# A change to a kernel

A Trainium2 kernel in raw Bass. Each change is traced through the code before it is run; then its result is given, and at the end why.

## The inputs

From the reference program:

~~~python
D_MODEL = 2048
BATCH = 1
SEQ = 256
DEPTH = 1
GRID_W = 64
CTX_LEN = 256
EPS = 1e-6
MLA_HEADS = 8
MLA_NOPE = 128
MLA_ROPE = 64
MLA_V = 128
MLA_Q_RANK = 512
MLA_KV_RANK = 512
MLA_SCALE = (MLA_NOPE + MLA_ROPE) ** -0.5
ROPE_BASE = 10000.0
NA_HEADS = 4
NA_HEAD_DIM = 128
NA_KH = 8
NA_KW = 16
NA_SCALE = NA_HEAD_DIM ** -0.5
FN_GROUPS = 4
FN_CH = 128
MLA_WIDTH = MLA_HEADS * MLA_V
NA_WIDTH = NA_HEADS * NA_HEAD_DIM
FN_WIDTH = FN_GROUPS * FN_CH
MIX_WIDTH = MLA_WIDTH + NA_WIDTH + FN_WIDTH
IN_SPLITS = (MLA_Q_RANK, MLA_KV_RANK, MLA_ROPE, NA_WIDTH, NA_WIDTH, NA_WIDTH, FN_WIDTH)
IN_COLS = sum(IN_SPLITS)
D_FF = 5632
CONV_W = 3
Q_BLOCK = 128
HEAD_DIM = 64
A_Q_HEADS = 16
A_KV_HEADS = 4
A_GROUP = A_Q_HEADS // A_KV_HEADS
WINDOW = 128
B_HEADS = 16
BLOCK = 128
D_FF_2 = ((8 * D_MODEL // 3 + 255) // 256) * 256
A_Q_W = A_Q_HEADS * HEAD_DIM
A_KV_W = A_KV_HEADS * HEAD_DIM
B_W = B_HEADS * HEAD_DIM
IN_WIDTH = sum(IN_SPLITS_2)
_drawn_inputs = setup_inputs
def setup_inputs(seed=0):
    out = dict(first_inputs(seed))
    for name, value in second_inputs(seed + 1).items():
        if name != "x":
            out[name + "_2"] = value
    return out
def setup_inputs(seed=0):
    import zlib
    import numpy as np
    out = dict(_drawn_inputs(seed))
    spreads = {}
    factors = {'g_attn': 7.577,
     'g_ffn': 3.292,
     'g_q': 8.0,
     'g_kv': 8.0,
     'na_rpb': 8.0,
     'conv_b': 4.058,
     'norm_mix_g_2': 5.144,
     'sink_logits_2': 17.777,
     'norm_ffn_g_2': 4.065,
     'norm_final_g_2': 7.653}
    for name, (base, spread) in spreads.items():
        noise = np.random.default_rng([zlib.crc32(name.encode()), seed]).standard_normal(out[name].shape)
        drawn = base * np.exp(spread * noise) if base else spread * noise
        out[name] = __import__('jax').numpy.asarray(drawn.astype(out[name].dtype))
    for name, factor in factors.items():
        out[name] = (out[name] * factor).astype(out[name].dtype)
    return out
~~~

## The kernel

This version passes the check below. Parts that the changes do not touch are left out, as marked.

~~~python
from contextlib import ExitStack
import numpy as np
import concourse.bass as bass
from concourse import mybir
F32 = mybir.dt.float32
F32R = mybir.dt.float32r
ALU = mybir.AluOpType
ACT = mybir.ActivationFunctionType
AX_X = mybir.AxisListType.X
P = 128
D = 2048
T = 256
KT = D // P
FF = 5632
FT = FF // P
R = 4
LEAD = R
CH = 1024
GW = 512
CPG = KT // 2
EPS = 1e-6
BIG = 1e30
MLA_H, NOPE, ROPE, VD, RANK = 8, 128, 64, 128, 512
RT = RANK // P
MLA_SCALE = (NOPE + ROPE) ** -0.5
NA_H, NA_ROWS, GRID_W, NA_KH, NA_KW = 4, 4, 64, 8, 16
NA_SCALE = 128 ** -0.5
FN_G = 4
HEADS = MLA_H + NA_H
# ... lines 30 to 47 left out
BASE = {}
N_CHUNKS = 0
for _s, _g, _n in STAGES:
    BASE[_s] = N_CHUNKS
    N_CHUNKS += _g * _n
N_EXTRA = 4 * D // GW * CPG
EXTRA = {}
# ... lines 55 to 58 left out
for _i in range(len(_pace) + 4):
    if _i >= 10 and _left:
        _spare += _pace[_i - 6] - 1
        _n = min(int(_spare), 3, _left)
        if _n:
            EXTRA[BASE["cq"] + _i] = _n
            _spare -= _n
            _left -= _n
# ... lines 67 to 85 stand in the diff
               ("out", 16), ("up", 88), ("down", 16), ("qa", 8), ("kva", 2), ("qkb", 16),
               ("gates", 32), ("bra", 16), ("brb", 16), ("out2", 16), ("up2", 88), ("down2", 16)):
    SUMS[_s] = N_SUMS
    N_SUMS += _n
# ... lines 90 to 96 left out
for _i, (_s, _n) in enumerate((("x", KT), ("ctx", KT), ("ckv", RT), ("cq", RT),
                               ("ffn", KT), ("fin", KT), ("mix2", KT), ("ffn2", KT), ("fin2", KT))):
    NORM[_s] = (_t, 0, _i, _n)
    _t += 0 if _s == "fin" else _n
def plus(base, it, per):
    return base if it is None else it * per + base
def host_tables():
# ... lines 104 to 132 left out
    col = np.arange(GRID_W)[None, :]
# ... lines 134 to 142 left out
def two_blocks(nc, xT, ctxT, vecs_d, w_mod, w_in, w_uq, w_ukv, rpb, w_fnet, w_out, w_up, w_down,
# ... lines 144 to 146 left out
    with ctx:
        def sem(name):
            return ctx.enter_context(nc.semaphore(name))
        top = [-(-nc.sbuf_base // 32) * 32]
        def place(name, shape, dt=F32, at=None):
            size = 4 * int(np.prod(shape[1:]))
            if at is None:
                at = top[0]
                top[0] += -(-size // 32) * 32
            assert at + size <= nc.sbuf_usable_end, (name, at + size - nc.sbuf_usable_end)
            return nc.alloc_sbuf_tensor_at(name, shape, dt, offset=at), at
        raw, _ = place("raw", [P, R, CH])
        hi, _ = place("hi", [P, R, CH], F32R)
        lo, _ = place("lo", [P, R, CH], F32R)
        x, _ = place("x", [P, KT, T])
        pair, _ = place("pair", [P, KT, 2, T], F32R)
        tmp, tmp_at = place("tmp", [P, 4, T])
        base, _ = place("base", [P, 2 * P + 2])
        ident, ones, pick = base[:, 0:P], base[:, P:2 * P], base[0:4, 2 * P:2 * P + 2]
        vecs, _ = place("vecs", [P, NV])
        mod, _ = place("mod", [P, 2, 6 * KT])
        csil, _ = place("csil", [P, KT, 2])
        csplit, _ = place("csplit", [P, KT, 4], F32R)
        gain, _ = place("gain", [P, 3, KT])
        std, _ = place("std", [P, T])
        rinv, _ = place("rinv", [P, 2, T])
        small, _ = place("small", [P, 8 * 24])
        rope, rope_at = place("rope", [P, 2 * T + P])
        cos, sin, rot = rope[:, 0:T], rope[:, T:2 * T], rope[:, 2 * T:2 * T + P]
        reg = top[0]
        K1 = 1024
        ctxpair, _ = place("ctxpair", [P, KT, 2, T], F32R, reg)
        cq, _ = place("cq", [P, RT, T], at=reg + 32 * K1)
        mrows, _ = place("mrows", [P, 2, GW], at=reg + 32 * K1)
        ckv, _ = place("ckv", [P, RT, 2, T], at=reg + 36 * K1)
        cqn, _ = place("cqn", [P, RT, 2, T], F32R, reg + 44 * K1)
        ckvn, _ = place("ckvn", [P, 2, RT, 2, T], F32R, reg + 52 * K1)
        kre, _ = place("kre", [P, 2, T], at=reg + 68 * K1)
        kro, _ = place("kro", [P, 2, T], at=reg + 70 * K1)
        qn, _ = place("qn", [P, NA_H, T], at=reg + 72 * K1)
        kn, _ = place("kn", [P, NA_H, 2, T], at=reg + 76 * K1)
        vn, _ = place("vn", [P, 4, GW], at=reg + 84 * K1)
        f_sb, _ = place("f_sb", [P, 2, GW], at=reg + 92 * K1)
        ctx_x, _ = place("ctx_x", [P, KT, T], at=reg + 76 * K1)
        dft, _ = place("dft", [P, 4 * T + 2 * P], at=reg)
        wfn, _ = place("wfn", [P, FN_G, P], at=reg + 5 * K1)
        uv, _ = place("uv", [P, FN_G, 2 * T], at=reg + 7 * K1)
        spec, _ = place("spec", [P, FN_G, T], at=reg + 15 * K1)
        knope, _ = place("knope", [P, MLA_H, 2, T], at=reg)
        v_sb, _ = place("v_sb", [P, 4, MLA_H * VD], at=reg + 16 * K1)
        qnope, _ = place("qnope", [P, MLA_H, T], at=reg + 32 * K1)
        qrope, _ = place("qrope", [P, MLA_H // 2, T], at=reg + 40 * K1)
# ... lines 199 to 205 stand in the diff
        gate, _ = place("gate", [P, 4, T], at=reg + 88 * K1)
        val, _ = place("val", [P, 4, T], at=reg + 92 * K1)
        qa, _ = place("qa", [P, PAIRS, T], at=reg)
        ka, _ = place("ka", [P, 2, T], at=reg + 8 * K1)
        va, _ = place("va", [P, 2, A_KV * HD], at=reg + 10 * K1)
        qkb, _ = place("qkb", [P, 2 * PAIRS, T], at=reg + 12 * K1)
        vb, _ = place("vb", [P, 2, B_H * HD], at=reg + 28 * K1)
        gates, _ = place("gates", [P, 2 * KT, T], at=reg + 36 * K1)
        W3 = 3 * P
        sa, _ = place("sa", [P, 2, 2, W3], at=reg + 68 * K1)
        saT, _ = place("saT", [P, 2, 2, W3], at=reg + 74 * K1)
        sp_, _ = place("sp_", [P, 2, 2, W3], at=reg + 80 * K1)
        zb, _ = place("zb", [P, 3, 2, W3], at=reg + 86 * K1)
        lnb, _ = place("lnb", [P, 2, W3], at=tmp_at)
        dist, _ = place("dist", [P, 2 * P], at=tmp_at + 3 * K1)
        stick, _ = place("stick", [P, 4 * P], at=rope_at)
        pair2, _ = place("pair2", [P, KT, 2, T], F32R, reg)
        ps = ctx.enter_context(nc.psum_tensor("ps", [P, 8, 512], F32))
        def vec(name, i=0, n=1, it=None, per=0):
            o = VEC[name][0] + i
            if it is None:
                return vecs[:, o:o + n]
            return vecs[:, bass.ds(it * per + o, n)]
        landed = [sem(f"landed{i}") for i in range(R)]
        s_x, s_ctx, s_vecs, s_tabs = sem("x_landed"), sem("ctx_landed"), sem("vecs_landed"), sem("tabs_landed")
# ... lines 231 to 236 stand in the diff
        sq_ready, sq_used, std_ready, rinv_ready = sem("sq_ready"), sem("sq_used"), sem("std_ready"), sem("rinv_ready")
        scaled, norm_hi, norm_lo = sem("scaled"), sem("norm_hi"), sem("norm_lo")
        zeroed = sem("zeroed")
        turned, rope_mul, roped = sem("turned"), sem("rope_mul"), sem("roped")
        uv_done, uv_copied, spec_done, spec_copied, fn_done = (sem("uv_done"), sem("uv_copied"), sem("spec_done"),
                                                              sem("spec_copied"), sem("fn_done"))
        o_hi, o_lo = sem("o_hi"), sem("o_lo")
        scores, biased, maxed, negmax = sem("scores"), sem("biased"), sem("maxed"), sem("negmax")
        exps, recips, probs = sem("exps"), sem("recips"), sem("probs")
        flipped, flips_copied, mixed = sem("flipped"), sem("flips_copied"), sem("mixed")
        bias_masked = sem("bias_masked")
        resid = sem("resid")
        centre, sides, silu_done, prod = sem("centre"), sem("sides"), sem("silu_done"), sem("prod")
        hid_hi, hid_lo = sem("hid_hi"), sem("hid_lo")
        tmp_read, qb_scaled, gated, merged = (sem("tmp_read"), sem("qb_scaled"),
                                                         sem("gated"), sem("merged"))
        m_hi, m_lo = sem("m_hi"), sem("m_lo")
        sw_scores, sw_biased, sw_max, sw_neg = sem("sw_scores"), sem("sw_biased"), sem("sw_max"), sem("sw_neg")
        sw_exps, sw_sum, sw_probs, sw_flip, sw_flipc = (sem("sw_exps"), sem("sw_sum"), sem("sw_probs"),
                                                       sem("sw_flip"), sem("sw_flipc"))
        sb_z, sb_zb, sb_ln, sb_sp, sb_suffix, sb_d, sb_a = (sem("sb_z"), sem("sb_zb"), sem("sb_ln"), sem("sb_sp"),
                                                           sem("sb_suffix"), sem("sb_d"), sem("sb_a"))
        sb_step = sem("sb_step")
        sq_piece, sq_added, sq_sum, mix_ms, x_between = (sem("sq_piece"), sem("sq_added"), sem("sq_sum"), sem("mix_ms"),
                                                         sem("x_between"))
# ... lines 262 to 267 stand in the diff
            prev = p - R
            if prev >= len(SEQ):
                e.wait_ge(lo_ready, plus(prev - N_EXTRA + 1, it, per))
            elif prev >= 0:
                kind, i = SEQ[prev]
# ... lines 273 to 279 stand in the diff
        def split_view(part, c, k, n):
            return part[:, c % R, 0:k * n].rearrange("p (k n) -> p k n", k=k)
        def pieces(c, *parts):
            r = raw[:, slot(c), :]
            ds = [p[:, c % R, :] for p in parts]
            if BASE["kr"] <= c < BASE["kr"] + 2:
                src = r[:, 0:CH // 2].rearrange("p (k n) -> p k n", n=ROPE)
                ds = [d.rearrange("p (k j n) -> p k j n", j=2, n=ROPE) for d in ds]
                return [[d[:, :, j] for d in ds] + [src] for j in range(2)]
            if BASE["uq"] <= c < BASE["ukv"]:
                n = 2 * 2 * (NOPE + ROPE)
                src = r[:, 0:n].rearrange("p (k m n) -> p k m n", k=2, m=2)
                ds = [d[:, 0:n].rearrange("p (k n) -> p k n", k=2) for d in ds]
                plain = [d[:, :, 0:2 * NOPE].rearrange("p k (m n) -> p k m n", m=2) for d in ds]
                rotary = [d[:, :, 2 * NOPE:].rearrange("p k (m n) -> p k m n", m=2) for d in ds]
                return [plain + [src[:, :, :, 0:NOPE]], rotary + [src[:, :, :, NOPE:]]]
            if BASE["qa"] <= c < BASE["kva"]:
                return [[d[:, k * GW:(k + 1) * GW].rearrange("p (i a d) -> p i a d", i=4, a=2) for d in ds]
                        + [r[:, k * GW:(k + 1) * GW].rearrange("p (a i d) -> p i a d", i=4, a=2)] for k in range(2)]
# ... lines 299 to 305 stand in the diff
                    m = e.activation(h, r, ACT.Copy)
                m.then_inc(hi_ready, 1)
        def split_lo(e, a, b, it=None, per=0):
            for c in range(a, min(b, N_CHUNKS)):
                e.wait_ge(hi_ready, plus(c + 1, it, per))
                for l, h, r in pieces(c, lo, hi):
                    m = e.tensor_tensor(l, r, h.bitcast(F32), ALU.subtract)
# ... lines 313 to 337 stand in the diff
            e.wait_ge(extra_used, 2 * CPG * b)
            for i in range(a, b):
                for m in range(4):
                    col = 4 * (i - a) + m
                    r = e.matmul(ps[:, bank, col:col + 1], late_acc(i)[:, m * P:(m + 1) * P], ones[:, 0:1],
                                 start=True, stop=True)
            r.then_inc(mod_sum, 1)
        def late_bias(e, n, a, b, bank):
            e.wait_ge(mod_sum, n)
            o = 2 * KT + 4 * a
            k = 4 * (b - a)
            e.tensor_tensor(mod[:, 0, o:o + k], ps[:, bank, 0:k], vec("b_mod", o, k), ALU.add).then_inc(late_mod, 1)
        def group(e, c0, n_chunks, kpc, w, jobs, it=None, per=0, need=None):
            for ch in range(n_chunks):
                c = c0 + ch
                e.wait_ge(lo_ready, plus(c + 1, it, per))
                for k in range(kpc):
                    kt = ch * kpc + k
                    if need is not None:
                        need(kt)
                    last = jobs(kt, split_view(hi, c, kpc, w)[:, k], split_view(lo, c, kpc, w)[:, k],
                                kt == 0, kt == n_chunks * kpc - 1)
                last.then_inc(weights_used, 1)
# ... lines 361 to 371 left out
            e.matmul(out, ahi, wlo, start=False, stop=False)
            return e.matmul(out, ahi, whi, start=False, stop=last)
        @block.sync
# ... lines 375 to 386 stand in the diff
                load(e, c, raw_view(c, 2, GW), wm[:, 2 * ch:2 * ch + 2, col:col + GW])
                if c == 6:
                    e.dma_start(x[:], xT.rearrange("(t p) n -> p t n", p=P)).then_inc(s_x, 16)
                if c == 22:
                    e.dma_start(ctx_x[:], ctxT.rearrange("(t p) n -> p t n", p=P)).then_inc(s_ctx, 16)
            def stream(w, stage, col, g=0, it=None, per=0, col_per=0, kts=2, n=GW, chunks=CPG):
                wv = w.rearrange("(t p) n -> p t n", p=P)
                for ch in range(chunks):
# ... lines 395 to 401 stand in the diff
                    stream(w_in, stage, col, kts=8, n=ROPE, chunks=2)
                else:
                    stream(w_in, stage, col)
            for g in range(4):
                stream(w_uq, "uq", g * 384, g, n=384, chunks=2)
            for g in range(4):
                stream(w_ukv, "ukv", g * GW, g, chunks=2)
# ... lines 409 to 417 stand in the diff
            ffn_stream(w_up, w_down, "up", "down")
            for g in range(2):
                stream(w_in2, "qa", g * GW, g)
            stream(w_in2, "kva", 1024)
            with e.Fori(0, 2) as j:
# ... lines 423 to 443 left out
        def _(e):
# ... lines 445 to 453 left out
            for r in range(NA_ROWS):
                a0 = NA_KH - 1 - r
                src = rpb[:, :, a0:a0 + NA_ROWS, :].rearrange("w h a c -> w h (a c)")
                e.dma_start(bias[(r % 2) * GRID_W:(r % 2 + 1) * GRID_W, :, r // 2, :], src).then_inc(s_bias, 16)
# ... lines 458 to 485 left out
        def square(e, n, src, scale=None):
# ... lines 487 to 490 left out
            else:
                e.activation(sq_slot[:, n % 2, 0], src[:, 0], ACT.Square, scale=scale[:, 0:1])
                e.activation(sq_slot[:, n % 2, 1], src[:, 1], ACT.Square, scale=scale[:, 1:2]).then_inc(sq_piece, 1)
        def add_square(e, n, acc, first, apart=1):
            e.wait_ge(sq_piece, n + 1)
            if first:
                e.tensor_copy(acc, sq_slot[:, n % 2]).then_inc(sq_added, 1)
# ... lines 498 to 512 left out
        def inv_rms(e, name, slot=0):
# ... lines 514 to 517 left out
        def norm_scale(e, name, t, src, g, slot=0, out=None):
# ... lines 519 to 560 left out
        SH1, SC1, GT1, SH2, SC2, GT2 = (KT * i for i in range(6))
        def modv(which, off, t, n=1):
# ... lines 563 to 576 left out
        def _(e):
# ... lines 578 to 612 left out
            e.wait_ge(sums_ready, SUMS["ckv"] + 8)
# ... lines 614 to 618 left out
            e.activation(rinv[:].rearrange("p s t -> p (s t)"), ps[:, STAT["ckv"], :], ACT.Sqrt, bias=vec("eps"),
                         scale=1.0 / RANK).then_inc(std_ready, 1)
# ... lines 621 to 641 left out
            for g in range(FN_G):
                e.wait_ge(fn_done, g + 1)
                e.activation(pair[:, HEADS + g, 0, :], ps[:, 4 + g, 0:T], ACT.Copy).then_inc(o_hi, 1)
# ... lines 645 to 650 left out
            for i in range(HEADS + 2):
# ... lines 652 to 660 left out
                if i < HEADS:
                    for t in range(2):
# ... lines 663 to 667 left out
                        e.activation(prob[:, i % 2, t, :], src, ACT.Exp, bias=small[:, 24 + n:25 + n],
                                     scale=MLA_SCALE if i < MLA_H else 1.0,
# ... lines 670 to 676 left out
                for i in range(2):
                    e.wait_ge(resid, RES["out"] + 4 * g + 2 * i + 2)
                    square(e, SQ["ffn"] + 2 * g + i, x[:, 4 * g + 2 * i:4 * g + 2 * i + 2, :])
            root(e, "ffn")
# ... lines 681 to 699 stand in the diff
                            e.activation(gate[:, m, :], tmp[:, m, :], ACT.Silu).then_inc(silu_done, 1)
                    for m in range(4):
# ... lines 702 to 715 stand in the diff
                    square(e, n + 2 * g + i, x[:, 4 * g + 2 * i:4 * g + 2 * i + 2, :])
            def down_splits(stage, norm):
                at = BASE[stage] + LEAD + CPG
                end = BASE[stage] + 4 * (FT // 2) + LEAD
                for g in range(4):
                    e_g = BASE[stage] + (g + 1) * (FT // 2) + LEAD
# ... lines 722 to 727 left out
                    for i in range(2):
                        e.wait_ge(resid, RES[stage] + 4 * g + 2 * i + 2)
# ... lines 730 to 736 left out
            e.activation(std[:], rinv[:, 1, :], ACT.Sqrt, bias=vec("eps")).then_inc(std_ready, 1)
            norm_hi_part(e, "mix2", SRC["mix2"][2])
            for g in range(2):
                for m in range(4):
                    e.wait_ge(sums_ready, SUMS["qa"] + 4 * g + m + 1)
                    e.activation(qa[:, 4 * g + m, :], tmp[:, m, :], ACT.Copy, scale=HD ** -0.5).then_inc(tmp_read, 1)
# ... lines 743 to 753 left out
            e.wait_ge(sums_ready, SUMS["qkb"] + 16)
            e.activation(qkb[:, 0:PAIRS, :], qkb[:, 0:PAIRS, :], ACT.Copy, scale=HD ** -0.5).then_inc(qb_scaled, 1)
# ... lines 756 to 762 left out
            with e.Fori(0, 4) as j:
                for g in range(2):
                    split_hi(e, b + g * CPG, b + (g + 1) * CPG, j, 2 * CPG)
                    for m in range(4):
                        e.wait_ge(sums_ready, plus(SUMS["gates"] + 4 * g + m + 1, j, 8))
                        e.activation(gates[:, bass.ds(j * 8 + 4 * g + m, 1), :].rearrange("p a t -> p (a t)"),
                                     tmp[:, m, :], ACT.Sigmoid).then_inc(tmp_read, 1)
            e.wait_ge(tmp_read, 8 + 2 * KT)
            e.dma_start(dist[:], dist_tab).then_inc(s_dist, 16)
            for i in range(PAIRS + 2):
                if i < PAIRS:
# ... lines 774 to 778 left out
                    e.activation(lnb[:], lnb[:], ACT.Exp, scale=-1.0).then_inc(sb_step, 1)
                    e.wait_ge(sb_step, 2 * i + 2)
                    e.activation(lnb[:], lnb[:], ACT.Ln, bias=1.0).then_inc(sb_ln, 1)
# ... lines 782 to 789 left out
                if i < PAIRS:
# ... lines 791 to 793 left out
                    for h in range(2):
                        for b_ in range(2):
                            q = slice(0, P) if b_ == 0 else slice(P, W3)
                            k = 2 * h + b_
                            e.activation(sa[:, i % 2, h, q], sa[:, i % 2, h, q], ACT.Exp,
                                         bias=small[:, 136 + k:137 + k],
# ... lines 800 to 826 left out
        def _(e):
# ... lines 828 to 941 left out
            for g in range(4):
# ... lines 943 to 945 left out
                e.tensor_tensor(tmp[:, g % 2, :], ps[:, g, 0:T], sin, ALU.mult).then_inc(rope_mul, 1)
                e.tensor_tensor(qrope[:, g, :], qrope[:, g, :], cos, ALU.mult).then_inc(roped, 1)
                e.wait_ge(rope_mul, 3 + g)
                e.wait_ge(roped, 5 + 2 * g)
                e.tensor_tensor(qrope[:, g, :], qrope[:, g, :], tmp[:, g % 2, :], ALU.add).then_inc(roped, 1)
# ... lines 951 to 963 left out
            for i in range(HEADS + 2):
                if i == 1:
                    e.wait_ge(s_bias, 16 * NA_ROWS)
                    e.wait_ge(s_dft, 48)
                    for h in range(NA_H):
                        v = bias[:, h].rearrange("p t (a c) -> p (t a) c", c=GRID_W)
                        mk = tmp[:, 3, 0:GRID_W].unsqueeze(1).to_broadcast([P, 2 * NA_ROWS, GRID_W])
                        e.tensor_tensor(v, v, mk, ALU.add).then_inc(bias_masked, 1)
                if i < HEADS:
                    for t in range(2):
                        n = 2 * i + t
                        e.wait_ge(scores, n + 1)
                        if i >= MLA_H:
# ... lines 977 to 983 left out
                            e.tensor_scalar(pb[:, T:2 * T], bk[:, T:2 * T], NA_SCALE, None, ALU.mult).then_inc(biased, 1)
# ... lines 985 to 990 left out
                        e.tensor_scalar(small[:, 24 + n:25 + n], small[:, n:n + 1],
                                        -(MLA_SCALE if i < MLA_H else 1.0), None, ALU.mult).then_inc(negmax, 1)
# ... lines 993 to 997 left out
                if i < HEADS:
                    for t in range(2):
                        n = 2 * i + t
                        e.wait_ge(exps, n + 1)
                        e.reciprocal(small[:, 72 + n:73 + n], small[:, 48 + n:49 + n]).then_inc(recips, 1)
# ... lines 1003 to 1016 stand in the diff
                    if it is None:
                        xt = x[:, t, :]
                        gv = None if gt is None else modv(0, gt, t)
                    else:
                        xt = x[:, bass.ds(it * per_t + t, 1), :].rearrange("p a t -> p (a t)")
                        gv = None if gt is None else mod[:, 0, bass.ds(it * per_t + gt + t, 1)]
                    e.wait_ge(sums_ready, plus(SUMS[stage] + t + 1, it, per_t))
                    e.scalar_tensor_tensor(out=xt, in0=tmp[:, m, :], scalar=1.0 if gv is None else gv, in1=xt,
                                           op0=ALU.mult, op1=ALU.add).then_inc(resid, 1)
            def onto_x(at, stage, size, gt, end, squared):
                b = BASE[stage]
                for g in range(4):
# ... lines 1029 to 1033 left out
                    for m in range(4):
                        if g:
                            e.wait_ge(resid, RES[stage] + 4 * (g - 1) + m + 1)
# ... lines 1037 to 1041 left out
                    residual(stage, g, gt, tiles=[3])
                    squared(g)
                return at
            def squared(name):
                def add(g):
# ... lines 1047 to 1082 stand in the diff
                    for m in range(4):
                        sum_out(m, tmp[:, m, :])
                        if conv and m:
                            taps(0, gate, m - 1)
                        c = b + LEAD + CPG + 2 * m
# ... lines 1088 to 1098 stand in the diff
                        if m == 3:
                            hidden_low(0)
                        c = b + LEAD + 2 * CPG + 2 * m
                        split_lo(e, c, c + 2, j, 2 * CPG)
# ... lines 1103 to 1108 stand in the diff
                    add_square(e, SQ["fin"] + 4 * g + i, sq_acc[:, i % 2], g == 0 and i < 2, 2)
            ffn("up", "down", 0, True, GT2, squared_twice)
            inv_rms(e, "fin")
            e.tensor_tensor(rinv[:, 1, :], rinv[:, 0, :], rinv[:, 0, :], ALU.mult).then_inc(mix_ms, 1)
            e.wait_ge(mix_ms, 1)
            e.wait_ge(sq_sum, 6)
            e.scalar_tensor_tensor(out=rinv[:, 1, :], in0=ps[:, STAT["mix2"], 0:T], scalar=1.0 / D, in1=rinv[:, 1, :],
                                   op0=ALU.mult, op1=ALU.mult).then_inc(mix_ms, 1)
            def block1_out(t):
                e.scalar_tensor_tensor(out=x[:, t, :], in0=x[:, t, :], scalar=vec("g_final", t), in1=rinv[:, 0, :],
                                       op0=ALU.mult, op1=ALU.mult).then_inc(x_between, 1)
# ... lines 1120 to 1148 left out
            with e.Fori(0, 2) as j:
                for g in range(2):
                    split_lo(e, b + LEAD + g * CPG, b + LEAD + (g + 1) * CPG, j, 2 * CPG)
                    e.wait_ge(weights_used, plus(b + (g + 1) * CPG, j, 2 * CPG))
# ... lines 1153 to 1158 left out
            with e.Fori(0, 4) as j:
                for g in range(2):
                    split_lo(e, b + LEAD + g * CPG, b + LEAD + (g + 1) * CPG, j, 2 * CPG)
                    e.wait_ge(weights_used, plus(b + (g + 1) * CPG, j, 2 * CPG))
                    e.wait_ge(tmp_read, plus(8 + 4 * g, j, 8))
                    for m in range(4):
                        sum_out(4 * g + m, tmp[:, m, :])
            e.wait_ge(tmp_read, 8 + 2 * KT)
            e.wait_ge(s_dist, 16)
            e.wait_ge(s_stick, 16)
            for i in range(PAIRS + 2):
                if i < PAIRS:
# ... lines 1171 to 1173 left out
                    for h in range(2):
                        s = -SLOPES[2 * i + h]
                        o = sa[:, i % 2, h]
                        e.scalar_tensor_tensor(out=o[:, 0:P], in0=dist[:, P:2 * P], scalar=s, in1=ps[:, h, 0:P],
                                               op0=ALU.mult, op1=ALU.add).then_inc(sw_biased, 1)
                        e.scalar_tensor_tensor(out=o[:, P:W3], in0=dist[:], scalar=s, in1=ps[:, h, P:W3],
                                               op0=ALU.mult, op1=ALU.add).then_inc(sw_biased, 1)
# ... lines 1181 to 1184 left out
                    e.tensor_tensor(zb[:, i % 3], ps[:, 2:4, 0:W3], mk, ALU.add).then_inc(sb_zb, 1)
# ... lines 1186 to 1256 left out
        def _(e):
# ... lines 1258 to 1282 left out
            def wide(banks, acts, n=4):
                def jobs(kt, whi, wlo, first, last):
                    for m in range(n):
                        for bk, act in zip(banks, acts):
                            r = features(e, bk + m, whi[:, m * P:(m + 1) * P], wlo[:, m * P:(m + 1) * P], act(kt),
                                         first, last)
                    return r
                return jobs
            def px(kt):
# ... lines 1292 to 1368 left out
            for g in range(4):
                if g:
                    e.wait_ge(sums_ready, SUMS["ukv"] + 4 * g)
# ... lines 1372 to 1383 left out
            e.wait_ge(sums_ready, SUMS["ukv"] + 16)
            e.wait_ge(rows_copied, ROWS["ukv"] + 16)
            def out_chunks(a, b):
                jobs = wide([0], [px])
                for c in range(a, b):
                    e.wait_ge(lo_ready, BASE["out"] + c + 1)
                    e.wait_ge(o_lo, FN_G + min(2 * c + 2, HEADS) if c < HEADS // 2 else FN_G + HEADS)
# ... lines 1391 to 1395 left out
            for i in range(HEADS + 2):
                if i == HEADS:
                    e.wait_ge(biased, 2 * 2 * NA_H)
                    e.wait_ge(exps, 2 * HEADS - 2 * NA_H)
# ... lines 1400 to 1439 left out
            e.wait_ge(o_lo, FN_G + HEADS)
            e.wait_ge(late_mod, 2)
            for g in range(1, 4):
                if g >= 2:
# ... lines 1444 to 1459 stand in the diff
                    for g in range(2):
                        e.wait_ge(sums_ready, plus(SUMS[s_down] - 4 + 4 * g, j, 8))
                        group(e, BASE[s_down] + g * FT // 2, FT // 2, 2, GW,
                              wide([4 * g], [lambda kt: hid[:, kt]]), j, FT, need=hidden)
                e.wait_ge(sums_ready, SUMS[s_down] + 16)
# ... lines 1465 to 1469 left out
            e.wait_ge(sums_ready, SUMS["qa"] + 4)
# ... lines 1471 to 1478 left out
            e.wait_ge(sums_ready, SUMS["kva"] + 2)
            with e.Fori(0, 2) as j:
                for g in range(2):
                    e.wait_ge(sums_ready, plus(SUMS["qkb"] - 4 + 4 * g, j, 8))
                    group(e, BASE["qkb"] + g * CPG, CPG, 2, GW, wide([4 - 4 * g], [px]), j, 2 * CPG)
            e.wait_ge(sums_ready, SUMS["qkb"] + 16)
# ... lines 1485 to 1491 left out
            with e.Fori(0, 4) as j:
                for g in range(2):
                    e.wait_ge(sums_ready, plus(SUMS["gates"] - 4 + 4 * g, j, 8))
                    group(e, BASE["gates"] + g * CPG, CPG, 2, GW, wide([4 * g], [px]), j, 2 * CPG)
            e.wait_ge(sums_ready, SUMS["gates"] + 32)
# ... lines 1497 to 1508 left out
            for i in range(PAIRS + 2):
# ... lines 1510 to 1559 left out
                if i >= 2:
# ... lines 1561 to 1563 left out
                    for br in range(2):
# ... lines 1565 to 1570 left out
                        for h in range(2):
# ... lines 1572 to 1575 left out
                            hv = hq // 4 if br == 0 else hq
# ... lines 1577 to 1599 left out
def toeplitz(rpb):
    wide = np.zeros(rpb.shape[:2] + (2 * GRID_W - 1,), rpb.dtype)
# ... lines 1602 to 1649 left out
~~~

## The check

Each version is built for the chip and then run in the instruction-level simulator with its race detector on. The run must end, and the outputs must be finite and agree with the reference within bounds. A version can fail by a data race, a semaphore race, a deadlock, NaN or inf, wrong values, a read of memory that it has not written, or a refusal by the build. The simulator fills memory that was never written with NaN and refuses most reads of bytes that still belong to an earlier tile.

## Change 1, to the kernel above

~~~diff
--- before.py
+++ after.py
@@ -67,19 +67,30 @@
 assert _left == 0, _left
 for _i in range(CPG):
     EXTRA[BASE["ukv"] + CPG // 2 + _i] = 2
-ATT_EXTRA = 24
-for _i in range(R, 28):
-    EXTRA[BASE["out"] + _i] = 1
-IN_X = 13
+for _i in range(16):
+    EXTRA[BASE["out"] + 5 + _i * 3 // 2] = 1
+IN_X = 10
+TURN = 2 * CPG
+UP_X = 8
+for _j in range(UP_X):
+    for _i in (2, 5, 8, 11):
+        EXTRA[BASE["up"] + _j * TURN + _i] = 1
+IN_TURN = 4
+X_END = BASE["up"] + UP_X * TURN
 SEQ = []
-for _c in range(BASE["up"]):
+for _c in range(X_END):
     SEQ.append(("weights", _c))
-    for _ in range(EXTRA.get(_c, 0) + (ATT_EXTRA if _c == BASE["out"] + R - 1 else 0)):
+    for _ in range(EXTRA.get(_c, 0)):
         SEQ.append(("extra", sum(q[0] == "extra" for q in SEQ)))
-assert SEQ[-1][0] == "weights" and len(SEQ) == BASE["up"] + N_EXTRA and N_EXTRA % R == 0
+assert all(q[0] == "weights" for q in SEQ[-R:]) and len(SEQ) == X_END + N_EXTRA and N_EXTRA % R == 0
 POS = {q: i for i, q in enumerate(SEQ)}
 def position(c):
-    return POS[("weights", c)] if c < BASE["up"] else c + N_EXTRA
+    return POS[("weights", c)] if c < X_END else c + N_EXTRA
+def loads_per(c, per):
+    return per + IN_TURN if BASE["up"] <= c < X_END else per
+def extra_tile(i):
+    n = 12 * CPG
+    return (i // CPG, i % CPG) if i < n else (12 + (i - n) % 4, (i - n) // 4)
 SUMS = {}
 N_SUMS = 0
 for _s, _n in (("cq", 4), ("ckv", 8), ("kr", 2), ("qn", 4), ("kn", 8), ("uq", 12), ("ukv", 16),
@@ -199,7 +210,7 @@
         prob, _ = place("prob", [P, 2, 2, 2 * T], at=reg + 44 * K1)
         probT, _ = place("probT", [P, 2, 4, T], at=reg + 52 * K1)
         bias, _ = place("bias", [P, NA_H, 2, T], at=reg + 60 * K1)
-        late, _ = place("late", [P, 4, GW], at=reg + 80 * K1)
+        late, _ = place("late", [P, 6, GW], at=reg + 76 * K1)
         hid, _ = place("hid", [P, FT, 2, T], F32R, reg)
         sq_acc, _ = place("sq_acc", [P, 2, 2, T], at=reg + 88 * K1)
         sq_slot, _ = place("sq_slot", [P, 2, 2, T], at=reg + 92 * K1)
@@ -231,6 +242,7 @@
         s_dft, s_bias, s_stick, s_dist = sem("dft_landed"), sem("bias_landed"), sem("stick_landed"), sem("dist_landed")
         mod_rows, mod_turned, hi_ready, lo_ready, weights_used = sem("mod_rows"), sem("mod_turned"), sem("hi_ready"), sem("lo_ready"), sem("weights_used")
         sums_ready, rows_copied = sem("sums_ready"), sem("rows_copied")
+        late_zero = sem("late_zero")
         csplit_hi, csplit_lo = sem("csplit_hi"), sem("csplit_lo")
         extra_used, mod_sum, late_mod, x_again = sem("extra_used"), sem("mod_sum"), sem("late_mod"), sem("x_again")
         silu_c, mod_ready, gain_ready = sem("silu_c"), sem("mod_ready"), sem("gain_ready")
@@ -262,6 +274,20 @@
         mixed2, o2_hi, o2_lo = sem("mixed2"), sem("o2_hi"), sem("o2_lo")
         stored = sem("stored")
         block = ctx.enter_context(nc.Block())
+        def hid_tile(j, j0, m):
+            if j is None:
+                return hid[:, 4 * j0 + m]
+            return hid[:, bass.ds(j * 4 + (4 * j0 + m), 1), :, :].rearrange("p a s t -> p (a s) t")
+        def for_turns(e, stage, turn):
+            if stage == "up":
+                with e.Fori(0, UP_X - 1) as j:
+                    turn(j, 0)
+                turn(None, UP_X - 1)
+                with e.Fori(0, 11 - UP_X) as j:
+                    turn(j, UP_X)
+            else:
+                with e.Fori(0, 11) as j:
+                    turn(j, 0)
         def slot(c):
             return position(c) % R
         def load(e, p, dst, src, it=None, per=0):
@@ -273,7 +299,7 @@
                 if kind == "weights":
                     e.wait_ge(lo_ready, plus(i + 1, it, per))
                 else:
-                    e.wait_ge(extra_used, 2 * (i + 1))
+                    e.wait_ge(extra_used, plus(2 * (i + 1), it, 2 * IN_TURN))
             e.dma_start(dst, src).then_inc(landed[p % R], 16)
         def raw_view(p, k, n):
             return raw[:, p % R, 0:k * n].rearrange("p (k n) -> p k n", k=k)
@@ -299,7 +325,7 @@
             return [ds + [r]]
         def split_hi(e, a, b, it=None, per=0):
             for c in range(a, min(b, N_CHUNKS)):
-                e.wait_ge(landed[slot(c)], plus(16 * (position(c) // R + 1), it, 16 * per // R))
+                e.wait_ge(landed[slot(c)], plus(16 * (position(c) // R + 1), it, 16 * loads_per(c, per) // R))
                 if c >= R:
                     e.wait_ge(weights_used, plus(c - R + 1, it, per))
                 for h, r in pieces(c, hi):
@@ -313,25 +339,28 @@
                 m.then_inc(lo_ready, 1)
                 if EXTRA.get(c, 0):
                     i = SEQ[position(c) + 1][1]
-                    accumulate(e, i, i + EXTRA[c])
-        def late_acc(i):
-            if i < IN_X:
-                return x[:, 2 * (i % 8):2 * (i % 8) + 2, :].rearrange("p a t -> p (a t)")
-            return late[:, i - IN_X, :]
-        def accumulate(e, a, b):
+                    accumulate(e, i, i + EXTRA[c], it)
+        def late_acc(g):
+            if g < IN_X:
+                return x[:, 2 * (g % 8):2 * (g % 8) + 2, :].rearrange("p a t -> p (a t)")
+            return late[:, g - 12 if g >= 12 else 4 + g - IN_X, :]
+        def accumulate(e, a, b, it=None):
             for i in range(a, b):
                 p = POS[("extra", i)]
-                e.wait_ge(landed[p % R], 16 * (p // R + 1))
-                acc = late_acc(i // CPG)
+                e.wait_ge(landed[p % R], plus(16 * (p // R + 1), it, 16 * (TURN + IN_TURN) // R))
+                g, ch = extra_tile(i)
+                acc = late_acc(g)
                 for k in range(2):
-                    kt = 2 * (i % CPG) + k
-                    w, c = raw_view(p, 2, GW)[:, k, :], csil[:, kt, 0:1]
-                    if kt == 0:
-                        if 8 <= i // CPG < IN_X:
+                    kt = 2 * ch + k
+                    w = raw_view(p, 2, GW)[:, k, :]
+                    c = csil[:, kt, 0:1] if it is None else \
+                        csil[:, bass.ds(it * 2 + kt, 1), 0:1].rearrange("p a b -> p (a b)")
+                    if kt == 0 and g < 12:
+                        if 8 <= g < IN_X:
                             e.wait_ge(mod_sum, 1)
                         e.tensor_scalar(acc, w, c, None, ALU.mult).then_inc(extra_used, 1)
                     else:
-                        e.wait_ge(extra_used, 2 * i + k)
+                        e.wait_ge(extra_used, plus(2 * i + k if g < 12 or k else 2 * i - 6, it, 2 * IN_TURN))
                         e.scalar_tensor_tensor(out=acc, in0=w, scalar=c, in1=acc, op0=ALU.mult, op1=ALU.add)\
                             .then_inc(extra_used, 1)
         def late_sums(e, a, b, bank):
@@ -375,12 +404,14 @@
         def _(e):
             e.dma_start(vecs[:], vecs_d).then_inc(s_vecs, 16)
             wm = w_mod.rearrange("(t p) n -> p t n", p=P)
-            def extras(p):
+            def extras(p, it=None, per=0):
                 while p + 1 < len(SEQ) and SEQ[p + 1][0] == "extra":
                     p += 1
                     i = SEQ[p][1]
-                    ch, col = i % CPG, 2 * D + i // CPG * GW
-                    load(e, p, raw_view(p, 2, GW), wm[:, 2 * ch:2 * ch + 2, col:col + GW])
+                    g, ch = extra_tile(i)
+                    col = 2 * D + g * GW
+                    rows = slice(2 * ch, 2 * ch + 2) if it is None else bass.ds(it * 2 + 2 * ch, 2)
+                    load(e, p, raw_view(p, 2, GW), wm[:, rows, col:col + GW], it, per)
             for c in range(8 * CPG):
                 g, ch = c // CPG, c % CPG
                 col = (D + g * GW) % (2 * D)
@@ -395,7 +426,7 @@
                     p = position(BASE[stage] + g * chunks + ch)
                     cols = slice(col, col + n) if it is None else bass.ds(it * col_per + col, n)
                     load(e, p, raw_view(p, kts, n), wv[:, kts * ch:kts * (ch + 1), cols], it, per)
-                    extras(p)
+                    extras(p, it, per)
             for stage, col in (("cq", 0), ("ckv", 512), ("kr", 1024), ("qn", 1088), ("kn", 1600), ("vn", 2112),
                                ("f", 2624)):
                 if stage == "kr":
@@ -409,9 +440,10 @@
             for g in range(4):
                 stream(w_out, "out", g * GW, g)
             def ffn_stream(up, down, s_up, s_down):
-                with e.Fori(0, 11) as j:
-                    stream(up, s_up, 0, 0, j, 2 * CPG, GW)
-                    stream(up, s_up, FF, 1, j, 2 * CPG, GW)
+                def turn(j, j0):
+                    stream(up, s_up, j0 * GW, 2 * j0, j, TURN, GW)
+                    stream(up, s_up, FF + j0 * GW, 2 * j0 + 1, j, TURN, GW)
+                for_turns(e, s_up, turn)
                 with e.Fori(0, 2) as j:
                     for g in range(2):
                         stream(down, s_down, g * GW, g, j, FT, 2 * GW, chunks=FT // 2)
@@ -681,19 +713,20 @@
             norm_hi_part(e, "ffn", SRC["ffn"][2], SRC["ffn"][3])
             def ffn(s_up, s_down, n_ffn, conv):
                 b = BASE[s_up]
-                with e.Fori(0, 11) as j:
+                def turn(j, j0):
+                    b = BASE[s_up] + TURN * j0
                     def centre_tap(group, buf, m):
                         e.activation(buf[:, m, :], tmp[:, m, :], ACT.Identity,
-                                     bias=vec("conv_b", FT * group + m, 1, j, 4),
-                                     scale=vec("conv_w", 2 * FT + FT * group + m, 1, j, 4)).then_inc(centre, 1)
+                                     bias=vec("conv_b", FT * group + m + 4 * j0, 1, j, 4),
+                                     scale=vec("conv_w", 2 * FT + FT * group + m + 4 * j0, 1, j, 4)).then_inc(centre, 1)
                     def hidden(m):
-                        e.wait_ge(prod, plus(44 * n_ffn + m + 1, j, 4))
-                        e.activation(hid[:, bass.ds(j * 4 + m, 1), 0, :].rearrange("p a t -> p (a t)"), val[:, m, :],
+                        e.wait_ge(prod, plus(44 * n_ffn + m + 1 + 4 * j0, j, 4))
+                        e.activation(hid_tile(j, j0, m)[:, 0, :], val[:, m, :],
                                      ACT.Copy).then_inc(hid_hi, 1)
                     for m in range(4):
                         c = b + LEAD + CPG + 2 * m
                         split_hi(e, c, c + 2, j, 2 * CPG)
-                        e.wait_ge(sums_ready, plus(SUMS[s_up] + m + 1, j, 8))
+                        e.wait_ge(sums_ready, plus(SUMS[s_up] + m + 1 + 8 * j0, j, 8))
                         if conv:
                             centre_tap(0, gate, m)
                         else:
@@ -702,14 +735,15 @@
                         c = b + LEAD + 2 * CPG + 2 * m
                         split_hi(e, c, c + 2, j, 2 * CPG)
                         if conv:
-                            e.wait_ge(sides, plus(2 * m + 2, j, 16))
+                            e.wait_ge(sides, plus(2 * m + 2 + 16 * j0, j, 16))
                             e.activation(gate[:, m, :], gate[:, m, :], ACT.Silu).then_inc(silu_done, 1)
-                            e.wait_ge(sums_ready, plus(SUMS[s_up] + 4 + m + 1, j, 8))
+                            e.wait_ge(sums_ready, plus(SUMS[s_up] + 4 + m + 1 + 8 * j0, j, 8))
                             centre_tap(1, val, m)
                         if m >= 2:
                             hidden(m - 2)
                     hidden(2)
                     hidden(3)
+                for_turns(e, s_up, turn)
             def resid_squares(stage, g, n):
                 for i in range(2):
                     e.wait_ge(resid, RES[stage] + 4 * g + 2 * i + 2)
@@ -1003,14 +1037,7 @@
                         e.wait_ge(recips, n + 1)
                         pb = prob[:, i % 2, t, :]
                         e.tensor_scalar(pb, pb, small[:, 72 + n:73 + n], None, ALU.mult).then_inc(probs, 1)
-                if i < HEADS:
-                    a = IN_X * CPG - ATT_EXTRA + 2 * i
-                    accumulate(e, a, a + 2)
             late_bias(e, 2, 8, IN_X, 4)
-            e.wait_ge(late_mod, 2)
-            e.scalar_tensor_tensor(out=gain[:, 2, :], in0=mod[:, 0, SC2:SC2 + KT], scalar=1.0,
-                                   in1=vec("g_ffn", 0, KT), op0=ALU.add, op1=ALU.mult).then_inc(gain_ready, 1)
-            e.wait_ge(gain_ready, 3)
             def residual(stage, g, gt, it=None, per_t=0, tiles=range(4)):
                 for m in tiles:
                     t = 4 * g + m
@@ -1047,36 +1074,42 @@
                     for i in range(2):
                         add_square(e, SQ[name] + 2 * g + i, sq_acc[:, 0], g == 0 and i == 0)
                 return add
+            e.memset(late[:, 0:4, :], 0.0).then_inc(late_zero, 1)
+            e.wait_ge(late_zero, 1)
             at = onto_x(at, "out", CPG, GT1, BASE["up"] + LEAD, squared("ffn"))
-            late_bias(e, 3, IN_X, 16, 2)
+            late_bias(e, 3, IN_X, 12, 2)
             e.wait_ge(late_mod, 3)
+            e.scalar_tensor_tensor(out=gain[:, 2, :], in0=mod[:, 0, SC2:SC2 + KT], scalar=1.0,
+                                   in1=vec("g_ffn", 0, KT), op0=ALU.add, op1=ALU.mult).then_inc(gain_ready, 1)
+            e.wait_ge(gain_ready, 3)
             inv_rms(e, "ffn")
             norm_apply(e, "ffn", *SRC["ffn"])
             def ffn(s_up, s_down, n_ffn, conv, gt, then):
-                b, u = BASE[s_up], SUMS[s_up]
-                with e.Fori(0, 11) as j:
+                u = SUMS[s_up]
+                def turn(j, j0):
+                    b = BASE[s_up] + TURN * j0
                     def taps(group, buf, m):
-                        e.wait_ge(centre, plus(4 * group + m + 1, j, 8))
+                        e.wait_ge(centre, plus(4 * group + m + 1 + 8 * j0, j, 8))
                         e.scalar_tensor_tensor(out=buf[:, m, 1:T], in0=tmp[:, m, 0:T - 1],
-                                               scalar=vec("conv_w", FT * group + m, 1, j, 4),
+                                               scalar=vec("conv_w", FT * group + m + 4 * j0, 1, j, 4),
                                                in1=buf[:, m, 1:T], op0=ALU.mult, op1=ALU.add).then_inc(sides, 1)
-                        e.wait_ge(sides, plus(8 * group + 2 * m + 1, j, 16))
+                        e.wait_ge(sides, plus(8 * group + 2 * m + 1 + 16 * j0, j, 16))
                         e.scalar_tensor_tensor(out=buf[:, m, 0:T - 1], in0=tmp[:, m, 1:T],
-                                               scalar=vec("conv_w", 4 * FT + FT * group + m, 1, j, 4),
+                                               scalar=vec("conv_w", 4 * FT + FT * group + m + 4 * j0, 1, j, 4),
                                                in1=buf[:, m, 0:T - 1], op0=ALU.mult, op1=ALU.add)\
                             .then_inc(sides, 1)
                     def product(m):
                         if conv:
                             taps(1, val, m)
-                            e.wait_ge(sides, plus(8 + 2 * m + 2, j, 16))
-                            e.wait_ge(silu_done, plus(m + 1, j, 4))
+                            e.wait_ge(sides, plus(8 + 2 * m + 2 + 16 * j0, j, 16))
+                            e.wait_ge(silu_done, plus(m + 1 + 4 * j0, j, 4))
                         else:
-                            e.wait_ge(sums_ready, plus(u + 4 + m + 1, j, 8))
+                            e.wait_ge(sums_ready, plus(u + 4 + m + 1 + 8 * j0, j, 8))
                         e.tensor_tensor(val[:, m, :], val[:, m, :] if conv else tmp[:, m, :], gate[:, m, :],
                                         ALU.mult).then_inc(prod, 1)
                     def hidden_low(m):
-                        e.wait_ge(hid_hi, plus(44 * n_ffn + m + 1, j, 4))
-                        hv = hid[:, bass.ds(j * 4 + m, 1), :, :].rearrange("p a s t -> p (a s) t")
+                        e.wait_ge(hid_hi, plus(44 * n_ffn + m + 1 + 4 * j0, j, 4))
+                        hv = hid_tile(j, j0, m)
                         e.tensor_tensor(hv[:, 1, :], val[:, m, :], hv[:, 0, :].bitcast(F32), ALU.subtract)\
                             .then_inc(hid_lo, 1)
                     e.wait_ge(weights_used, plus(b + CPG, j, 2 * CPG))
@@ -1088,11 +1121,13 @@
                         split_lo(e, c, c + 2, j, 2 * CPG)
                     if conv:
                         taps(0, gate, 3)
-                        e.wait_ge(sides, plus(8, j, 16))
+                        e.wait_ge(sides, plus(8 + 16 * j0, j, 16))
                     e.wait_ge(weights_used, plus(b + 2 * CPG, j, 2 * CPG))
+                    if conv and j is None:
+                        late_bias(e, 4, 12, 16, 0)
                     for m in range(4):
                         if not conv:
-                            e.wait_ge(silu_done, plus(44 * n_ffn + m + 1, j, 4))
+                            e.wait_ge(silu_done, plus(44 * n_ffn + m + 1 + 4 * j0, j, 4))
                         sum_out(4 + m, tmp[:, m, :])
                         if m:
                             product(m - 1)
@@ -1103,6 +1138,7 @@
                     product(3)
                     for m in (1, 2, 3):
                         hidden_low(m)
+                for_turns(e, s_up, turn)
                 onto_x(BASE[s_down] + LEAD + CPG, s_down, FT // 2, gt, BASE[s_down] + 4 * (FT // 2) + LEAD, then)
             def squared_twice(g):
                 for i in range(4):
@@ -1444,16 +1480,20 @@
                     e.wait_ge(sums_ready, SUMS["out"] + 4 * (g - 1))
                 group(e, BASE["out"] + g * CPG, CPG, 2, GW, wide([4 * (g % 2)], [px]))
             e.wait_ge(sums_ready, SUMS["out"] + 12)
-            late_sums(e, IN_X, 16, 2)
+            late_sums(e, IN_X, 12, 2)
             sum_squares(e, 28, sq_acc[:, 0], STAT["ffn"])
             e.wait_ge(late_mod, 3)
             def ffn(s_up, s_down, n_ffn, name, stat_no):
                 e.wait_ge(std_ready, stat_no)
-                with e.Fori(0, 11) as j:
+                def turn(j, j0):
                     for g in range(2):
-                        e.wait_ge(sums_ready, plus(SUMS[s_up] - 4 + 4 * g, j, 8))
-                        group(e, BASE[s_up] + g * CPG, CPG, 2, GW, wide([4 * g], [px]), j, 2 * CPG,
+                        e.wait_ge(sums_ready, plus(SUMS[s_up] - 4 + 4 * g + 8 * j0, j, 8))
+                        group(e, BASE[s_up] + (2 * j0 + g) * CPG, CPG, 2, GW, wide([4 * g], [px]), j, TURN,
                               need=normed(name))
+                    if s_up == "up" and j is None:
+                        late_sums(e, 12, 16, 0)
+                        e.wait_ge(late_mod, 4)
+                for_turns(e, s_up, turn)
                 def hidden(kt):
                     e.wait_ge(hid_lo, 44 * n_ffn + kt + 1)
                 with e.Fori(0, 2) as j:
~~~

### Trace

1. Hunks in order.
   - Extras table: 24 attention extras and 24 "out" extras become 16 on "out" and 32 on "up" turns 0–7. `position`, `loads_per` and `extra_tile` follow.
   - `late` grows from 4 to 6 tiles, at reg+76K.
   - `late_zero` is new. `hid_tile` and `for_turns` split the "up" loop into 7 turns, one static turn and 3 turns.
   - `load` and `accumulate` gain dynamic counts on `landed` and `extra_used`, and `split_hi` a new step on `landed`.
   - Sync: `extras` take `it`, and `ffn_stream` uses turns.
   - ACT: the ffn body is offset by `j0`.
   - Vector: attention accumulates are removed, the gain step moves, `late` is cleared, and `late_bias` 4 is added on bank 0.
   - PE: `late_sums(10,12)` goes to bank 2 and `late_sums(12,16)` to bank 0.

2. Do the extras total 128? `N_EXTRA` = 16*8 = 128. The old assertion gives pace + 16 + 24 + 24 = 128, so pace = 64. New: 64+16+16+32 = 128. The "out" offsets are 5,6,8,9,…,26,27, all distinct. The last four chunks before "up" and the last four of turn 7 (offsets 12–15) are weights, so both the assertion and the slot pattern hold.

3. Tile mapping. Extras 0–95 are linear, g 0–11. Extra 96+4j+q is g = 12+q, ch = j. Extras 64–79 (g 8, 9) stay on "ukv" and reuse x tiles 0 and 1 behind `e.wait_ge(mod_sum, 1)`. Groups 10 and 11 use late[4] and late[5]; 12–15 use late[0..3].

4. Do slots stay constant across turns? A turn loads 20 items, in positions u0 u1 u2 x0 u3 u4 u5 x1 u6 u7 u8 x2 u9 u10 u11 x3 u12..u15. 20 % 4 = 0, so each slot repeats, and `landed` advances 16*20/4 = 80 per turn, matching `loads_per`. The previous occupant of x1 is x0, waited for as `plus(2*(i+1), it, 8)`. For u15 it is x3. For x0 it is u15 of the turn before, or out chunk 31 at turn 0, a weight with the right count at j=0 and +16 each turn. Only one load per slot is in flight.

5. Which extras does the vector loop reach? A turn splits b+12..b+27, so at j=0 it meets offsets 18, 21, 24, 27, the extras of turn 1: i = 100..103, ch = 1. The scalar index is `it * 2 + kt`, so j=6 reaches ch 7. Turn 0's extras lie at up+2..11, split statically before the loop. The static turn splits up to turn 8 offset 11, where `EXTRA` has nothing. Turns 8–10 start at `X_END`, where `position` is c+128 and the step is 16. Each extra is accumulated exactly once.

6. Accumulator order. For g≥12 and k=0, the previous writer is extra i-4, second half, which brings `extra_used` to 2(i-4)+2 = 2i-6: the waited value. For k=1 it is 2i+1. Both step by 8 per turn. At ch=0 the tile is read after the memset; `e.wait_ge(late_zero, 1)` closes that.

7. Is `csil[...].rearrange("p a b -> p (a b)")` legal with stride 2? Both grouped dims have size 1. The old `hid` view merged a size-1 dim of unrelated stride the same way, so the form builds. The scalar is [P,1] fp32 in SBUF.

8. Aliasing of late, 76K–88K. kn is 76–84K, vn 84–92K, and hid covers 0–88K. The memset follows the attention loop, where the vector waits `scores` for every head, so kn reads are over. late[4] over vn is first written at out chunk 5. In the old code chunk 4's accumulate needed `extra_used` past the extras of iteration 11, so the out splits come late, evidently in `onto_x`. The exact line is left out, as is the `o_hi` copy's wait on `mixed`. hid turn j fills 8j..8j+8K, so 76K is first reached in turn 9, after `late_bias` 4 in turn 7; the ACT write also waits `prod` of turn 9. sq_acc starts at 88K, clear of late.

9. Modulation columns. Group g gives columns 32+4g. SC2 is 64–79, groups 8–11, and GT2 is 80–95, groups 12–15. With IN_X=10, `late_bias` 2 covers 64–71 and `late_bias` 3 covers 72–79. The gain step would be early at its old place, but it has moved behind `e.wait_ge(late_mod, 3)`. `late_sums(10,12)` waits `extra_used` 192, met by out chunk 27. GT2 is read in "down", after PE's `e.wait_ge(late_mod, 4)`.

10. Could `late_sums(12,16)` overwrite bank 0 before the vector has read turn 7's gate sum? The second group waits only for SUMS+56, the sums of turn 6, and `extra_used` 256 is also met in turn 6. But PE's second group needs `lo_ready` through chunk b+15. The vector runs `sum_out(0)` before splitting b+12, b+13, and `sum_out(1)` before b+14, b+15. The Trainium skill gives VectorE as strict FIFO, so `lo_ready` b+16 implies that bank 0 was read. Only bank 0, columns 0–15, is written. Then PE stops at `late_mod` 4 while the vector reads, so there is no collision either way.

11. Deadlock at turn 7? The vector waits `weights_used` b+16, then `mod_sum` 4. PE sends both without needing a later vector step, and then waits for `late_mod` 4, which the vector sends. The cycle does not form. The condition `j is None` occurs only in "up" on both engines.

12. Offsets in the three parts. Sums step 8, sides 16, prod 4, centre 8, silu 4; each gains the matching multiple of j0. At turn 10: j=2, j0=8, `hid` index 8+32+m = 40+m, at most 43. Columns are j*512 + j0*512. Static views of `vecs` and `hid[:, 28+m]` have the dynamic views' shapes. "up2" runs j0=0 over 11 turns as before.

13. Removed waits. The vector's `late_mod` 2 wait went with the gain step. GT1 comes from `late_bias` 1, and later cross-engine waits (`exps` after `negmax`) order it. `late_sums` 2 now waits 160 rather than 208, which no longer implies that the attention probabilities are finished. Its bank-4 neighbours stand in left-out lines, so some risk stays open there.

14. Forecast: no printed line gives a fault. The riskiest new access is bank 0 in `late_sums(e, 12, 16, 0)`, closed by the `lo_ready` wait in `group` together with `sum_out(0)` preceding the splits. The remaining doubt is the weaker wait before bank 4. A pass is expected.

Verdict before the run: it passes the check (chance of passing: 80 in 100).

### Result

The version passed the check.

## Why change 1 passed

A near version failed with a data race:

~~~text
RaceCondition: Single-core race (core 0)
WRITE(raw_49) without proper synchronization with prior op READ(raw_49) which is Activation instruction #381, but this WRITE is only synchronized with Activation instructions through #380. The current op is SDMA packets on HWDGE queue of SP (qSPDynamicHW) engines 0,1,2,3,4,5,6,7,8,9,10,11,12,13,14,15 (#284 on engine 0).
Prior Instruction I-3432 : ACT Activation wait:S[weights_used]>=R[Activation_tmp_3429] out=[dt.float32r@hi_50_set+1024:[[4096, 128], [1, 1024]]] in=[dt.float32@raw_49_set+1024:[[4096, 128], [1, 1024]], 0, 1, 0] func=ActivationFunctionType.Copy  update:S[hi_ready]++1
[cut]
~~~

From that version to this one:

~~~diff
--- before.py
+++ after.py
@@ -405,5 +405,5 @@
             e.dma_start(vecs[:], vecs_d).then_inc(s_vecs, 16)
             wm = w_mod.rearrange("(t p) n -> p t n", p=P)
-            def extras(p, it=None):
+            def extras(p, it=None, per=0):
                 while p + 1 < len(SEQ) and SEQ[p + 1][0] == "extra":
                     p += 1
@@ -412,5 +412,5 @@
                     col = 2 * D + g * GW
                     rows = slice(2 * ch, 2 * ch + 2) if it is None else bass.ds(it * 2 + 2 * ch, 2)
-                    load(e, p, raw_view(p, 2, GW), wm[:, rows, col:col + GW], it)
+                    load(e, p, raw_view(p, 2, GW), wm[:, rows, col:col + GW], it, per)
             for c in range(8 * CPG):
                 g, ch = c // CPG, c % CPG
@@ -427,5 +427,5 @@
                     cols = slice(col, col + n) if it is None else bass.ds(it * col_per + col, n)
                     load(e, p, raw_view(p, kts, n), wv[:, kts * ch:kts * (ch + 1), cols], it, per)
-                    extras(p, it)
+                    extras(p, it, per)
             for stage, col in (("cq", 0), ("ckv", 512), ("kr", 1024), ("qn", 1088), ("kn", 1600), ("vn", 2112),
                                ("f", 2624)):
~~~

The easiest break is the first extra of each of "up" turns 0 to 7. Such a turn loads 16 weight chunks and 4 extras, 20 items, with extras after offsets 2, 5, 8 and 11. That first extra takes the raw slot of the weight four positions earlier: offset 15 of the previous turn, or the last "out" chunk in turn 0. So `load` takes the branch `e.wait_ge(lo_ready, plus(i + 1, it, per))`, whose target must rise by 16 per turn.

`extras(p, it, per)` and its inner `load(..., it, per)` supply that 16. In the near version `per` kept `load`'s default 0, so the target stayed at turn 0's value. In the rolled turns 1 to 6 the DMA could overwrite the slot while its chunk was still being split; turn 7 is static, so its target was right. The message names the pair: an SP-queue DMA writing `raw_49`, and the Activation Copy #381 from raw to hi, with the write ordered only through #380.

The other three extras follow an extra in that slot, and their wait steps by `2 * IN_TURN`, which does not use `per`. The rule comes from the code and the message: reusing a slot needs a wait on the split that last read it. Waiting on `lo_ready` covers ACT too, because `split_lo` first waits on `hi_ready`.

The trace in hindsight. The forecast was right. Step 4 decided it: "a weight with the right count at j=0 and +16 each turn" is exactly the wait that the near version lacked, though the step does not quote how `extras` hands `per` on. Step 14 ranked bank 0 as riskier. Step 3 is false in one detail: extras 64–79 begin at offset 4 of "ukv", which streams only 4*2 = 8 chunks, so extras 72–79 (g 9) follow the first four "out" chunks and do not stay on "ukv"; the `mod_sum` wait covers both groups all the same. Step 5 ("split statically before the loop"), step 8 (reads of vn) and step 13 (the order of GT1, bank 4) rest on left-out lines. Step 10 leans on FIFO order, which is issue order, and on the unprinted body of `sum_out`. The pass settles these doubts for the simulator; nothing was run on a chip.

To carry over. When prefetches are added inside a rolled loop, check for each load which earlier load last held its slot, and that the wait on that occupant steps by its own semaphore's increments per trip, including where a helper passes the step on through a default argument.
